# A change to a kernel

A Trainium2 kernel in Tile for eight cores. Each change is traced through the code before it is run; then its result is given, and at the end why.

## The inputs

From the reference program:

~~~python
D_MODEL = 1024
BATCH = 1
SEQ = 256
DEPTH = 4
N_MIXERS = 4
D_FF = 2816
EPS = 1e-6
MASK_VALUE = -1e30
DIL_PATTERNS = ((128, 1), (512, 4), (2048, 16))
N_GROUPS_A = len(DIL_PATTERNS)
HEADS_PER_GROUP = 8
HEAD_DIM_A = 64
ATTN_WIDTH = HEADS_PER_GROUP * HEAD_DIM_A
BAND_BLOCK = 64
CONV_WIDTH = 31
FOURIER_GROUPS = 4
FOURIER_GROUP_DIM = D_MODEL // FOURIER_GROUPS
GLA_HEADS = 4
GLA_DK = D_MODEL // 2
GLA_DV = D_MODEL
GLA_HEAD_K = GLA_DK // GLA_HEADS
GLA_HEAD_V = GLA_DV // GLA_HEADS
GLA_GATE_RANK = 16
GLA_TAU = 16.0
GLA_CHUNK = 64
N_ATTN_LAYERS = (DEPTH + 3) // 4
N_CONV_LAYERS = (DEPTH + 2) // 4
N_FOURIER_LAYERS = (DEPTH + 1) // 4
N_GLA_LAYERS = DEPTH // 4
kernel_name = "hybrid_interleaved_bidir_encoder"
F32 = jnp.float32
_drawn_inputs = setup_float32
def setup_float32(seed: int = 0) -> dict:
    key = jax.random.key(0)
    ks = iter(jax.random.split(key, 32))
    def nrm(shape, fan_in):
        return jax.random.normal(next(ks), shape, F32) * (fan_in ** -0.5)
    def gain(shape):
        return 1.0 + 0.02 * jax.random.normal(next(ks), shape, F32)
    def bias(shape, scale=0.02):
        return scale * jax.random.normal(next(ks), shape, F32)
    D = D_MODEL
    return {
        "x": jax.random.normal(next(ks), (BATCH, SEQ, D), F32),
        "norm_g": gain((DEPTH, 3, D)),
        "final_norm_g": gain((D,)),
        "ffn_w1": nrm((DEPTH, 2, D, D_FF), D),
        "ffn_w3": nrm((DEPTH, 2, D, D_FF), D),
        "ffn_w2": nrm((DEPTH, 2, D_FF, D), D_FF),
        "attn_w_qkv": nrm((N_ATTN_LAYERS, D, N_GROUPS_A * 3 * ATTN_WIDTH), D),
        "attn_w_o": nrm((N_ATTN_LAYERS, ATTN_WIDTH, D), ATTN_WIDTH),
        "conv_w_pw1": nrm((N_CONV_LAYERS, D, 2 * D), D),
        "conv_b_pw1": bias((N_CONV_LAYERS, 2 * D)),
        "conv_w_dw": nrm((N_CONV_LAYERS, CONV_WIDTH, D), CONV_WIDTH),
        "conv_b_dw": bias((N_CONV_LAYERS, D)),
        "conv_ln_g": gain((N_CONV_LAYERS, D)),
        "conv_ln_b": bias((N_CONV_LAYERS, D)),
        "conv_w_pw2": nrm((N_CONV_LAYERS, D, D), D),
        "conv_b_pw2": bias((N_CONV_LAYERS, D)),
        "fnet_w": nrm((N_FOURIER_LAYERS, D, D), D),
        "fnet_b": bias((N_FOURIER_LAYERS, D)),
        "gla_w_in": nrm((N_GLA_LAYERS, D, 2 * GLA_DK + 2 * GLA_DV), D),
        "gla_w_a1": nrm((N_GLA_LAYERS, 2, D, GLA_GATE_RANK), D),
        "gla_w_a2": nrm((N_GLA_LAYERS, 2, GLA_GATE_RANK, GLA_DK), GLA_GATE_RANK),
        "gla_b_a": bias((N_GLA_LAYERS, 2, GLA_DK), 0.1),
        "gla_norm_g": gain((N_GLA_LAYERS, GLA_DV)),
        "gla_w_o": nrm((N_GLA_LAYERS, GLA_DV, D), GLA_DV),
    }
def setup_float32(seed=0):
    import zlib
    import numpy as np
    out = dict(_drawn_inputs(seed))
    spreads = {}
    factors = {'final_norm_g': 2.773,
     'conv_b_pw1': 4.027,
     'conv_ln_g': 4.01,
     'conv_ln_b': 4.43,
     'conv_b_pw2': 2.822,
     'fnet_b': 3.279,
     'gla_b_a': 3.538,
     'gla_norm_g': 8.0}
    for name, (base, spread) in spreads.items():
        noise = np.random.default_rng([zlib.crc32(name.encode()), seed]).standard_normal(out[name].shape)
        drawn = base * np.exp(spread * noise) if base else spread * noise
        out[name] = __import__('jax').numpy.asarray(drawn.astype(out[name].dtype))
    for name, factor in factors.items():
        out[name] = (out[name] * factor).astype(out[name].dtype)
    return out
def setup_inputs():
    return {k: jnp.asarray(v).astype(jnp.bfloat16) for k, v in setup_float32(0).items()}
~~~

## The kernel

This version passes the check below. Parts that the changes do not touch are left out, as marked.

~~~python
import numpy as np
import ml_dtypes
from concourse import mybir
import concourse.bass as bass
BF = mybir.dt.bfloat16
F32 = mybir.dt.float32
U8 = mybir.dt.uint8
ACT = mybir.ActivationFunctionType
ALU = mybir.AluOpType
AX = mybir.AxisListType
GROUPS = [list(range(8))]
EPS = 1e-6
GO = [0, 2, 1]
FT = [(0, 128), (128, 128), (256, 96)]
def input_shard_spec():
    A = ("core_a", "core_b", "hbm")
    H = ("core_a", "core_b")
    return {
        "ffn_w1": (None, None, None, A),
        "ffn_w3": (None, None, None, A),
        "ffn_w2": (None, None, A, None),
        "attn_w_o": (None, A, None),
# ... lines 23 to 35 left out
def _slopes():
    s = np.exp2(-8.0 * np.arange(1, 25, dtype=np.float64) / 24).astype(np.float32)
    hi = s.astype(ml_dtypes.bfloat16).astype(np.float32)
    both = np.stack([hi, s - hi], axis=-1).reshape(3, 8, 2).transpose(1, 0, 2).reshape(8, 1, 6)
    return np.ascontiguousarray(np.broadcast_to(both, (8, 128, 6))).astype(np.float32)
def _dist():
    i = np.arange(256)[:, None]
    j = np.arange(256)[None, :]
    dist = np.abs(i - j)
    out = np.zeros((128, 2, 3, 256), dtype=np.float32)
    valid = [dist <= 64, (dist % 4) == 0, (dist % 16) == 0]
    for g in range(3):
        b = np.where(valid[g], -dist, -1e33)
        for t in range(2):
            out[:, t, g] = b[t * 128 : t * 128 + 128]
    return out.astype(ml_dtypes.bfloat16).reshape(128, 6 * 256)
def _dft():
    k = np.arange(256)
    ang = 2 * np.pi * ((k[:, None] * k[None, :]) % 256) / 256
    c = np.cos(ang) / 16
    s = np.sin(ang) / 16
    out = np.stack([c, s, -s])
    out = out.reshape(3, 2, 128, 256).transpose(2, 0, 1, 3)
    return np.ascontiguousarray(out).astype(ml_dtypes.bfloat16)
def _gla_masks():
    j = np.arange(128)[:, None]
    i = np.arange(128)[None, :]
    same = (j // 64) == (i // 64)
    return np.stack([same & (j <= i), same & (j > i)], axis=1).astype(np.uint8)
def kernel(tc, ins, outs):
    nc = tc.nc
    V, S, T, P, SP = nc.vector, nc.scalar, nc.tensor, nc.gpsimd, nc.sync
# ... lines 68 to 79 left out
    ):
        PB = {"up": 3, "y": 2, "m": 3}
        def bk(tag, name=None, dt=F32, n=512):
            return ps.tile([128, n], dt, tag=tag, bufs=PB[tag], name=name or tag)
# ... lines 84 to 86 left out
        def gate(inst, after):
            if after is not None:
                tc.add_manual_dep(
                    inst.ins, after.ins.name,
                    mybir.DependencyInfo(mybir.DependencyClass.Sync, mybir.DependencyReason.DATA),
                    reason="paced load")
        def load(dst, src, after=None):
            i = SP.dma_start(out=dst, in_=src)
            gate(i, after)
            return i
        mms, clock = [], [0.0]
        def MM(o, w, x, start, stop):
            m = T.matmul(o, w, x, start=start, stop=stop, skip_group_check=True)
            clock[0] += x.shape[-1] / 2000.0
            mms.append((clock[0], m))
            return m
        def anchor(inst, us):
            clock[0] += us
            mms.append((clock[0], inst))
        def idle(us):
            clock[0] += us
        def cost(ap):
            n = 1
            for d in ap.shape:
                n *= d
            run = ap.shape[-1] * 2
            return n * 2 / 330e3 * (2 if run < 512 else 1) + 0.1
        def halves(p, least):
            n = p[0].shape[1]
            if cost(p[1]) < least or n % 2:
                return [p]
            return [(p[0][:, a : a + n // 2], p[1][:, a : a + n // 2]) for a in (0, n // 2)]
        def paced(pieces, lo=0.0, hi=0.95, fine=True):
            pieces = [q for p in pieces for q in halves(p, 0.5 if fine else 1.0)]
            cs = [cost(p[1]) for p in pieces]
            done, k = 0.0, 0
            for p, c in zip(pieces, cs):
                f = lo + (hi - lo) * done / sum(cs)
                done += c
                while mms[k][0] < f * clock[0] and k < len(mms) - 1:
                    k += 1
                load(p[0], p[1], mms[k][1])
            mms.clear()
            clock[0] = 0.0
        def warm(n):
            w = bk("m", "warm")
            for _ in range(n):
                T.matmul(w[:, 0:128], ones[:], ones[:], start=True, stop=True, skip_group_check=True)
        feed = []
        def drip(n, inst):
            for _ in range(min(n, len(feed))):
                p = feed.pop(0)
                load(p[0], p[1], inst)
        def follow(inst, first):
            tc.add_manual_dep(
                inst.ins, first.ins.name,
                mybir.DependencyInfo(mybir.DependencyClass.NoSync, mybir.DependencyReason.DATA),
                reason="send order")
        def now(pieces):
            for p in pieces:
                load(p[0], p[1])
        ident = wp.tile([128, 128], BF, name="ident")
        ones = wp.tile([128, 128], BF, name="ones")
        V.memset(ones[:], 1.0 / 1024)
        mones = wp.tile([128, 1], BF, name="mones")
        V.memset(mones[:], -1.0 / 1024)
        xs = wp.tile([128, 2, 1024], BF, name="xs", tag="sh1")
        vec0 = wp.tile([8, 128], BF, name="vec0")
        vec1 = wp.tile([16, 128], BF, name="vec1")
        xo = wp.tile([128, 2, 128], BF, name="xo")
# ... lines 157 to 161 left out
        def load_ffn(n):
            l, k = n // 2, n % 2
            w1 = fw.tile([128, 8, 352], BF, name="w1")
            w3 = fw.tile([128, 8, 352], BF, name="w3")
            w2 = fw.tile([128, 3, 1024], BF, name="w2")
            s1 = ins["ffn_w1"][l, k].rearrange("(c p) f -> p c f", p=128)
            s3 = ins["ffn_w3"][l, k].rearrange("(c p) f -> p c f", p=128)
            ffw[n] = (w1, w3, w2)
            out = []
            for c in range(0, 8, 2):
                out.append((w1[:, c : c + 2], s1[:, c : c + 2]))
                out.append((w3[:, c : c + 2], s3[:, c : c + 2]))
            for c in range(3):
                r = min(128, 352 - c * 128)
                out.append((w2[:r, c, :], ins["ffn_w2"][l, k, c * 128 : c * 128 + r]))
            ld[n] = out
            return out
        now(load_ffn(0)[:8])
        load(xs[:, 1, :], ins["x"][0, 128:256, :])
        now(ld[0][8:])
        load(xo[:], ins["x"][0].rearrange("(t p) (r d) -> r p t d", p=128, d=128)[bass.ds(pid, 1)][0])
        slope = wp.tile([128, 6], F32, name="slope")
# ... lines 184 to 186 left out
        vec2 = wp.tile([64, 128], BF, name="vec2")
        VO = {}
        def load_vecs():
            out = []
            r = 0
            def put(nm, n, src):
                nonlocal r
                VO[nm] = r
                out.append((vec2[r : r + n, :], src))
                r += n
            put("wdw", 31, ins["conv_w_dw"][0])
            bp = ins["conv_b_pw1"].rearrange("o (t r p) -> r (o t) p", t=2, p=128)
            put("bpw1", 2, bp[bass.ds(pid, 1)].rearrange("r t p -> (r t) p"))
            put("bdw", 1, ins["conv_b_dw"][:, :])
            put("lng", 1, ins["conv_ln_g"][:, :])
            put("lnb", 1, ins["conv_ln_b"][:, :])
            put("bpw2", 1, ins["conv_b_pw2"][:, :])
            put("fb", 1, ins["fnet_b"][:, :])
            put("ba", 2, ins["gla_b_a"][0])
            put("gn", 1, ins["gla_norm_g"][:, :])
            return out
        dist = wp.tile([128, 6, 256], BF, name="dist", tag="sh2")
        sdiag = wp.tile([128, 6, 128], BF, name="sdiag")
        wqkv = wp.tile([128, 8, 576], BF, name="wqkv", tag="sh3")
        wo = wp.tile([64, 1024], BF, name="wo", tag="sh4")
        def load_attn():
            out = []
            src = ins["attn_w_qkv"][0].rearrange("(c p) (t r d) -> r t p c d", p=128, r=8, d=64)
            order = [0, 3, 1, 4, 6, 7, 2, 5, 8]
            for n, t in enumerate(order):
                out.append((wqkv[:, :, n * 64 : n * 64 + 64], src[bass.ds(pid, 1), t][0]))
            for t in range(2):
                out.append((dist[:, t * 3 : t * 3 + 3, :], c_dist[:, t * 768 : t * 768 + 768].rearrange("p (a b) -> p a b", b=256)))
            out.append((wo[:], ins["attn_w_o"][0]))
            return out
        wpw1 = wp.tile([128, 8, 256], BF, name="wpw1", tag="sh1")
        wpw2 = wp.tile([128, 8, 128], BF, name="wpw2")
        def load_conv():
            out = []
            src = ins["conv_w_pw1"][0].rearrange("(c p) (t r d) -> r t p c d", p=128, r=8, d=128)
            for t in range(2):
                out.append((wpw1[:, :, t * 128 : t * 128 + 128], src[bass.ds(pid, 1), t][0]))
            src = ins["conv_w_pw2"][0].rearrange("(c p) d -> p c d", p=128)
            for c in range(0, 8, 4):
                out.append((wpw2[:, c : c + 4], src[:, c : c + 4]))
            return out
        wf = wp.tile([128, 8, 128], BF, name="wf")
        dft = wp.tile([128, 3, 2, 256], BF, name="dft")
        def load_four():
            out = []
            src = ins["fnet_w"][0].rearrange("(c p) d -> p c d", p=128)
            for c in range(0, 8, 4):
                out.append((wf[:, c : c + 4], src[:, c : c + 4]))
            for i in range(3):
                out.append((dft[:, i], c_dft[:, i]))
            four.extend(out)
            return out
        gw = wp.tile([128, 8, 640], BF, name="gw", tag="sh3")
        ga1 = wp.tile([128, 8, 32], BF, name="ga1")
        ga2 = wp.tile([32, 256], BF, name="ga2")
        gwo = wp.tile([128, 1024], BF, name="gwo", tag="sh4")
        gmask = wp.tile([128, 2, 128], U8, name="gmask")
        def load_gla():
# ... lines 250 to 252 left out
            for n, t in enumerate(idx):
                for c in range(0, 8, 4):
                    out.append((gw[:, c : c + 4, n * 128 : n * 128 + 128], src[bass.ds(t, 1), :, c : c + 4][0]))
            for d in range(2):
                out.append((ga1[:, :, d * 16 : d * 16 + 16], ins["gla_w_a1"][0, d].rearrange("(c p) r -> p c r", p=128)))
                out.append((ga2[d * 16 : d * 16 + 16, d * 128 : d * 128 + 128], ins["gla_w_a2"][0, d]))
            out.append((gwo[:], ins["gla_w_o"][0]))
            out.append((gmask[:], c_mask[:, :, :]))
            lg_.extend(out)
            return out
        V.memset(ga2[:], 0.0)
        ones256 = wp.tile([128, 1], BF, name="ones256")
        V.memset(ones256[:], 1.0 / 256)
        mhalf = wp.tile([128, 2], F32, name="mhalf")
        V.memset(mhalf[:], -0.5)
        identf = wp.tile([128, 128], F32, name="identf")
        HALF = range(2)
        gcol = wp.tile([128, 8], F32, name="gcol")
        gown = wp.tile([128, 2, 13], F32, name="gown")
        hT, ssq, h = [None, None], [None, None], [None, None]
        for t in HALF:
            ssq[t] = ac.tile([128, 8], F32, tag=f"ssq{t}", name=f"ssq{t}")
            V.memset(ssq[t][:], EPS / 7.0)
        def initial(t):
            hT[t] = ac.tile([128, 8, 128], BF, tag=f"hT{t}", name=f"hT{t}")
            xq = ac.tile([128, 1024], BF, name="xq", bufs=1)
            def square():
                S.activation(xq[:], xs[:, t, :], ACT.Square, scale=1.0 / 32.0, accum_out=ssq[t][:, 0:1])
            if t == 0:
                square()
            pts = [bk(("y", "m")[t], "xps", BF, 1024) for _ in range(2)]
            for c in range(8):
                T.transpose(pts[c // 4][:, (c % 4) * 128 : (c % 4) * 128 + 128], xs[:, t, c * 128 : c * 128 + 128], ident[:])
            yield
            if t == 0:
                pt = bk("m", "gps", BF, 1024)
                T.transpose(pt[:, 0:8], vec0[:], ident[0:8, 0:8])
                V.tensor_copy(gcol[:], pt[:, 0:8])
                warm(5)
            for cc in range(4):
                V.tensor_scalar(hT[t][:, cc, :], pts[0][:, cc * 128 : cc * 128 + 128], gcol[:, cc : cc + 1], None, op0=ALU.mult)
                c = cc + 4
                S.activation(hT[t][:, c, :], pts[1][:, cc * 128 : cc * 128 + 128], ACT.Copy, scale=gcol[:, c : c + 1])
            if t == 0:
                V.tensor_copy(identf[:], ident[:])
            yield
            if t == 1:
                square()
            yield
        def own_state():
            pt = bk("m", "ops", BF, 1024)
            T.transpose(pt[:, 0:13], vec1[0:13, :], ident[0:13, 0:13])
            V.tensor_copy(gown[:, 0, :], pt[:, 0:13])
            V.tensor_scalar(gown[:, 1, :], pt[:, 0:13], 0.5, None, op0=ALU.mult)
            pt = bk("m", "xops", BF, 1024)
            for t in HALF:
                T.transpose(pt[:, t * 128 : t * 128 + 128], xo[:, t, :], ident[:])
            for t in HALF:
                h[t] = ac.tile([128, 128], F32, name=f"h{t}")
                V.tensor_copy(h[t][:], pt[:, t * 128 : t * 128 + 128])
        def own_g(n, half=0):
            return gown[:, half, n : n + 1]
        def rcol(parts):
            rc = ac.tile([128, 1], F32, name="rc", bufs=4)
            V.reduce_sum(rc[:], parts, AX.X)
            powed[0] = P.tensor_tensor(rc[:], rc[:], mhalf[:, 0:1], ALU.pow)
            return rc
        def brow(cols, name="rs", dt=F32):
            n = cols.shape[1]
            bp = bk("m", "bp")
            for i in range(n):
                MM(bp[:, i * 128 : i * 128 + 128], cols[:, i : i + 1].to_broadcast([128, 128]), identf[:], True, True)
            rs = ac.tile([128, n, 128], dt, name=name)
            S.copy(rs[:], bp[:, 0 : n * 128].rearrange("p (n s) -> p n s", n=n))
            return rs
        pending, early, fillers, sent, powed = [], [], [], [None], [None]
        def fill(n):
            for _ in range(min(n, len(fillers))):
                fillers.pop(0)()
        def slot(part=2):
            if pending:
                for _ in range(part):
                    if next(pending[0], None) is None:
                        pending.clear()
                        break
        def scaled(base, gi):
            hp = ac.tile([128, 128], F32, name="hp", bufs=4)
            V.tensor_scalar(hp[:], base, own_g(gi), None, op0=ALU.mult)
            return hp
        def send_state(cc, t, src, scale, base, hp, gi, sems, dst, sqd):
            hg = ac.tile([128, 128], BF, name="hg", bufs=4)
            V.scalar_tensor_tensor(hg[:], src, own_g(gi, int(scale == 0.5)), hp[:], op0=ALU.mult, op1=ALU.add)
            hn = ac.tile([128, 128], F32, tag=f"h{t}", name=f"h{t}")
            V.scalar_tensor_tensor(hn[:], src, scale, base, op0=ALU.mult, op1=ALU.add)
            sq = ac.tile([128, 128], BF, name="sq", bufs=4)
            S.activation(sq[:], hn[:], ACT.Square)
            i1 = cc.remote_dma_broadcast_einops(dst[:], hg[:], remote_sem=sems[0], repeat="R p f -> S p R f")
            sent[0] = cc.last_trigger
            yield 2
            sp = bk("m", "ss")
            MM(sp[:, 0:1], sq[:], ones[:, 0:1], True, True)
            so = ac.tile([128, 1], F32, name="so", bufs=4)
# ... lines 355 to 359 left out
        def out_tiles(t):
            dst = ac.tile([128, 8, 128], BF, tag=f"hT{t}", name=f"hT{t}")
            sqd = ac.tile([128, 8], F32, tag=f"ssq{t}", name=f"ssq{t}")
            return dst, sqd
        def evac(t, ys, rc=None):
            y = ac.tile([128, 8, 128], BF, tag=f"ys{t}", name=f"ys{t}")
            if rc is None:
                V.tensor_copy(y[:, 0:4, :], ys[0][:].rearrange("p (c s) -> p c s", c=4))
                S.copy(y[:, 4:8, :], ys[1][:].rearrange("p (c s) -> p c s", c=4))
                return y
            V.tensor_scalar(y[:, 0:4, :], ys[0][:].rearrange("p (c s) -> p c s", c=4), rc, None, op0=ALU.mult)
            S.activation(y[:, 4:8, :], ys[1][:].rearrange("p (c s) -> p c s", c=4), ACT.Copy, scale=rc)
            return y
        def reduce_send(t, y, scale, gi):
            z = ac.tile([128, 8, 128], BF, tag=f"z{t}", name=f"z{t}")
# ... lines 375 to 387 left out
        def last_send(cc, t, z, dst, sqd):
            pt = bk("m", "hps")
            MM(pt[:, 0:128], h[t][:], identf[:], True, True)
            hr = ac.tile([128, 128], F32, name="hr")
# ... lines 392 to 396 left out
            hn = ac.tile([128, 128], F32, name="hnr")
            V.scalar_tensor_tensor(hn[:], sm[:, 0:128], 0.5, hr[:], op0=ALU.mult, op1=ALU.add)
            hg = ac.tile([128, 128], BF, name="hgr")
            V.tensor_tensor(hg[:], hn[:], grow[:], ALU.mult)
            sq = ac.tile([128, 128], BF, name="sq", bufs=4)
            so = ac.tile([128, 1], F32, name="so", bufs=4)
# ... lines 403 to 410 left out
        grow = wp.tile([128, 128], F32, name="grow")
        def final_row():
            pt = bk("m", "gps2")
            MM(pt[:, 0:128], gown[:, 0, 12:13].to_broadcast([128, 128]), identf[:], True, True)
            S.copy(grow[:], pt[:, 0:128])
        def start(gen):
            next(gen)
            pending.append(gen)
        def direct_send(t, src, base, hp, gi):
            dst, sqd = out_tiles(t)
            with tc.collective(replica_groups=GROUPS, shared_outs=[dst[:], sqd[:]], sems=2, stream=f"s{t}") as cc:
                yield from send_state(cc, t, src, 1.0, base, hp, gi, cc.sems, dst, sqd)
        def out_mm(w, x, tag="y"):
            ys = [bk(tag, "y"), bk(tag, "y")]
            for d in range(2):
                MM(ys[d][:], x, w[:, d * 512 : d * 512 + 512], True, True)
            return ys
        def out_proj(t, ys, rc, scale, gi, w0=14, w1=16):
            y = evac(t, ys, rc)
            if t == 1:
                warm(w0)
                slot(1)
                warm(w1)
                slot()
            start(reduce_send(t, y, scale, gi))
        def ffn(gi, nl):
            w1, w3, w2 = ffw.pop(nl)
            def up_half(t, fi, cs):
                f0, fn = FT[fi]
                for c in cs:
                    MM(ups[fi][:fn, 0:128], w1[:, c, f0 : f0 + fn], hT[t][:, c, :], c == 0, c == 7)
                    MM(ups[fi][:fn, 128:256], w3[:, c, f0 : f0 + fn], hT[t][:, c, :], False, c == 7)
            def scale_up(fi):
                f0, fn = FT[fi]
                tt = ac.tile([128, 2, 128], BF, name="tt", bufs=4)
                if fi == 2:
                    for i in range(2):
                        V.tensor_tensor(tt[:fn, i, :], ups[fi][:fn, i * 128 : i * 128 + 128], rs[:fn, 0, :], ALU.mult)
                else:
                    V.tensor_tensor(tt[:fn], ups[fi][:fn, 0:256].rearrange("p (a s) -> p a s", a=2),
                                    rs[:fn].to_broadcast([fn, 2, 128]), ALU.mult)
                sg = ac.tile([128, 128], BF, name="sg", bufs=4)
                S.activation(sg[:fn], tt[:fn, 0, :], ACT.Silu)
                return tt, sg
            def gate_up(fi, tt, sg):
                fn = FT[fi][1]
                V.tensor_tensor(act[:fn, fi, :], sg[:fn], tt[:fn, 1, :], ALU.mult)
            def down(fi):
                f0, fn = FT[fi]
                for d in range(2):
                    MM(ys[d][:], act[:fn, fi, :], w2[:fn, fi, d * 512 : d * 512 + 512], fi == 0, fi == 2)
            for t in HALF:
                act = ac.tile([128, 3, 128], BF, name="act")
# ... lines 464 to 470 left out
                else:
                    up_half(t, 0, range(8))
                    cut = 6 if t else 3 if early else 1 if nl == 5 else 6
                    while early:
                        early.pop(0)()
                    up_half(t, 1, range(cut))
                    rs = brow(rc[:])
# ... lines 478 to 488 left out
                ys = [bk("y"), bk("y")]
                down(0)
                slot()
                gate_up(2, *s2)
                if nl == 0 and t == 0:
                    next(x1)
                fill(8)
                down(1)
                down(2)
                y = evac(t, ys)
                if nl == 0 and t == 0:
                    next(x1)
                    own_state()
                start(reduce_send(t, y, 0.5, gi))
                if nl == 0 and t == 0:
                    for q in range(6):
                        V.tensor_scalar(sdiag[:, q, :], ident[:], slope[:, q : q + 1], None, op0=ALU.mult)
        def attention(gi):
            with tc.sbuf_pool(name="mp_attn", bufs=2, reuse_waits="tile") as mp:
                sps = [[bk("up", "s00"), bk("up", "s01")], [bk("y", "s10"), bk("y", "s11")]]
                def sreg(t, o):
                    return sps[t][o // 2][:, (o % 2) * 256 : (o % 2) * 256 + 256]
                def put_bias(t):
                    for o, g in enumerate(GO):
                        for q in range(2):
                            MM(sreg(t, o), sdiag[:, g * 2 + q, :], dist[:, t * 3 + g, :], q == 0 and o != 1, False)
                qk = mp.tile([128, 4, 256], BF, name="qk", bufs=1)
                vs = mp.tile([128, 2, 192], BF, name="vs", bufs=1)
                def project(t):
                    put_bias(t)
                    s = slice(t * 128, t * 128 + 128)
                    rc = rcol(ssq[t][:])
                    ab = bk("m", "ab")
                    for c in range(8):
                        for i in range(2):
                            MM(ab[:, i * 128 : i * 128 + 128], wqkv[:, c, i * 128 : i * 128 + 128], hT[t][:, c, :], c == 0 and i == 0, c == 7)
                    rs = brow(rc[:])
                    r = rs[:, 0, :]
                    V.scalar_tensor_tensor(qk[:, 0, s], ab[:, 0:128], 0.125, r, op0=ALU.mult, op1=ALU.mult)
                    V.tensor_tensor(qk[:, 1, s], ab[:, 128:256], r, ALU.mult)
                    if t == 0:
                        slot(1)
                    cd = bk("m", "cd")
                    for c in range(8):
                        for i in range(2):
                            MM(cd[:64, i * 128 : i * 128 + 128], wqkv[:, c, 256 + i * 64 : 320 + i * 64], hT[t][:, c, :], c == 0 and i == 0, c == 7)
                    if t == 1:
                        vals(t, rc)
                    V.scalar_tensor_tensor(qk[:64, 2, s], cd[:64, 0:128], 0.125, r[:64], op0=ALU.mult, op1=ALU.mult)
                    V.tensor_tensor(qk[:64, 3, s], cd[:64, 128:256], r[:64], ALU.mult)
                    if t == 0:
                        slot()
                        vals(t, rc)
                def vals(t, rc):
                    vp = bk("m", "vp")
                    for c in range(8):
                        MM(vp[:, 0:192], hT[t][:, c, :], wqkv[:, c, 384:576], c == 0, c == 7)
                    S.activation(vs[:, t, :], vp[:, 0:192], ACT.Copy, scale=rc[:])
                project(0)
                S.preload_act_table_set("exp_and_others")
                project(1)
                for t in HALF:
                    for o, g in enumerate(GO):
                        lo, hi, a = ((0, 64, 0), (64, 128, 0), (0, 64, 2))[g]
                        MM(sreg(t, o), qk[lo:hi, a, t * 128 : t * 128 + 128], qk[lo:hi, a + 1, :], False, True)
                warm(27)
                mx, pr, sm, rls, pT, tp, op, oT = ([None, None] for _ in range(8))
                for t in HALF:
                    mx2 = mp.tile([128, 2], F32, name="mx2")
                    anchor(V.reduce_max(mx2[:, 0:1], sps[t][0][:], AX.X, negate=True), 1.0)
                    anchor(V.reduce_max(mx2[:, 1:2], sps[t][1][:, 0:256], AX.X, negate=True), 0.4)
                    mx[t] = mp.tile([128, 1], F32, name="mx")
                    V.tensor_tensor(mx[t][:], mx2[:, 0:1], mx2[:, 1:2], ALU.min)
                def exps(t):
                    pr[t] = mp.tile([128, 768], BF, name="pr")
                    sm[t] = mp.tile([128, 2], F32, name="smx")
                    anchor(S.activation(pr[t][:, 0:512], sps[t][0][:], ACT.Exp, bias=mx[t][:], accum_out=sm[t][:, 0:1]), 0.6)
                    S.activation(pr[t][:, 512:768], sps[t][1][:, 0:256], ACT.Exp, bias=mx[t][:], accum_out=sm[t][:, 1:2])
                def inverse(t):
                    rl = mp.tile([128, 1], F32, name="rl")
                    V.tensor_tensor(rl[:], sm[t][:, 0:1], sm[t][:, 1:2], ALU.add)
                    V.reciprocal(rl[:], rl[:])
                    rls[t] = rl
                def flip(t):
                    tp[t] = [bk("m", "tp0"), bk("m", "tp1")]
                    for k in range(6):
                        MM(tp[t][k // 3][:, (k % 3) * 128 : (k % 3) * 128 + 128], pr[t][:, k * 128 : k * 128 + 128], ident[:], True, True)
                def flip_out(t):
                    pT[t] = mp.tile([128, 768], BF, name="pT")
                    V.tensor_copy(pT[t][:, 0:384], tp[t][0][:, 0:384])
                    if t == 0:
                        V.tensor_copy(pT[t][:, 384:768], tp[t][1][:, 0:384])
                    else:
                        S.copy(pT[t][:, 384:768], tp[t][1][:, 0:384])
                def values(t):
                    op[t] = bk("up", "op")
                    for k in range(6):
                        g, jt = GO[k // 2], k % 2
                        MM(op[t][:64, 0:128], vs[:, jt, g * 64 : g * 64 + 64], pT[t][:, k * 128 : k * 128 + 128], k == 0, k == 5)
                    oT[t] = mp.tile([64, 128], BF, name="oT")
                    V.tensor_copy(oT[t][:], op[t][:64, 0:128])
                exps(0)
                exps(1)
                flip(0)
                warm(5)
                flip_out(0)
                inverse(0)
                inverse(1)
                values(0)
                flip(1)
                flip_out(1)
                out_proj(0, out_mm(wo, oT[0][:]), rls[0][:], 1.0, gi)
                values(1)
                warm(6)
                out_proj(1, out_mm(wo, oT[1][:], "up"), rls[1][:], 1.0, gi, 14, 14)
                warm(12)
                S.preload_act_table_set("silu_and_others")
                early.append(lambda: slot(1))
        vcol = wp.tile([128, 64], F32, name="vcol")
        diag = wp.tile([128, 31, 128], BF, name="diag", tag="sh2")
        hbg = wp.tile([128, 1], F32, name="hbg")
        def prep_vecs():
            pt = bk("m", "vps", BF, 1024)
            T.transpose(pt[:, 0:41], vec2[0:41, :], ident[0:41, 0:41])
            V.tensor_copy(vcol[:, 0:41], pt[:, 0:41])
            def one(k):
                if k % 2:
                    S.activation(diag[:, k, :], ident[:], ACT.Copy, scale=vcol[:, k : k + 1])
                else:
                    V.tensor_scalar(diag[:, k, :], ident[:], vcol[:, k : k + 1], None, op0=ALU.mult)
            for k in range(31):
                fillers.append(lambda k=k: one(k))
            o = VO["bpw1"] + 1
            V.tensor_scalar(hbg[:], vcol[:, o : o + 1], 0.5, None, op0=ALU.mult)
        def vc(nm, i=0):
            return vcol[:, VO[nm] + i : VO[nm] + i + 1]
        wab = wp.tile([128, 8, 256], BF, name="wab")
        def prep_four(units):
            for u in units:
                pt = bk("m", "abp")
                for cs in range(2):
                    for kc in range(2):
                        MM(pt[:, cs * 128 : cs * 128 + 128], dft[:, cs, kc, (u % 2) * 128 : (u % 2) * 128 + 128],
                           wf[:, u // 2 * 2 + kc, :], kc == 0, kc == 1)
                S.copy(wab[:, u, :], pt[:, 0:256])
        zpad = wp.tile([128, 286], BF, name="zpad")
        V.memset(zpad[:], 0.0)
        def conv(gi):
            with tc.sbuf_pool(name="mp_conv", bufs=2, reuse_waits="tile") as mp:
                cv, zc, zq, zb, hb, zst, zT, var, ms = ([None, None] for _ in range(9))
                def glu(t):
# ... lines 640 to 645 left out
                    ct = mp.tile([128, 2, 128], F32, name="ct")
                    V.tensor_tensor(ct[:, 1, :], up[:, 128:256], rs[:, 0, :], ALU.mult)
                    th = mp.tile([128, 128], F32, name="th")
# ... lines 649 to 652 left out
                def taps(t, a, b, ks, first):
                    for k in ks:
                        MM(cv[t][:, a:b], diag[:, k, :], zpad[:, k + t * 128 + a : k + t * 128 + b], first and k == 0, k == 30)
                def biased(t):
                    zb[t] = mp.tile([128, 128], BF, name="zb")
                    S.activation(zb[t][:], cv[t][:, 0:128], ACT.Identity, bias=vc("bdw"))
                    zq[t] = mp.tile([128, 128], BF, name="zq")
                    S.activation(zq[t][:], cv[t][:, 0:128], ACT.Square, bias=vc("bdw"))
                def stats(t):
                    zst[t] = mp.tile([128, 8, 3], F32, name="zst")
                    with tc.collective(replica_groups=GROUPS, shared_outs=[zst[t][:]], sems=1, stream=f"s{t}") as cc:
# ... lines 664 to 667 left out
                        so = mp.tile([128, 3], F32, name="zso")
# ... lines 669 to 671 left out
                    zc[t] = mp.tile([128, 128], F32, name="zc")
                    V.tensor_scalar(zc[t][:], cv[t][:, 0:128], vc("bdw"), None, op0=ALU.add)
                    return cc.last_trigger
                def moments(t):
                    ms[t] = mp.tile([128, 3], F32, name="ms")
                    V.reduce_sum(ms[t][:], zst[t][:].rearrange("p r k -> p k r"), AX.X)
                    var[t] = mp.tile([128, 1], F32, name="var")
                    V.scalar_tensor_tensor(var[t][:], ms[t][:, 0:1], ms[t][:, 2:3], ms[t][:, 1:2], op0=ALU.mult, op1=ALU.add)
                    V.tensor_scalar(var[t][:], var[t][:], 0.0, EPS, op0=ALU.max, op1=ALU.add)
                    P.tensor_tensor(var[t][:], var[t][:], mhalf[:, 0:1], ALU.pow)
                zn = [None, None]
                def center(t):
                    rows = bk("m", "lnr")
                    MM(rows[:, 0:128], ms[t][:, 0:1].to_broadcast([128, 128]), identf[:], True, True)
                    zn[t] = mp.tile([128, 128], F32, name="zn")
                    V.tensor_tensor(zn[t][:], zc[t][:], rows[:, 0:128], ALU.subtract)
                def norm(t):
                    rows = bk("m", "lnr")
                    MM(rows[:, 0:128], var[t][:].to_broadcast([128, 128]), identf[:], True, True)
                    V.tensor_tensor(zn[t][:], zn[t][:], rows[:, 0:128], ALU.mult)
                    za = mp.tile([128, 128], BF, name="za")
                    S.activation(za[:], zn[t][:], ACT.Silu, bias=vc("lnb"), scale=vc("lng"))
                    zT[t] = mp.tile([128, 8, 128], BF, name="zT")
                    hb[t] = mp.tile([128, 128], F32, name="hb2")
                    V.tensor_scalar(hb[t][:], h[t][:], vc("bpw2"), None, op0=ALU.add)
                    return za
                def gather(t, za):
                    with tc.collective(replica_groups=GROUPS, shared_outs=[zT[t][:]], sems=1, stream=f"s{t}") as cc:
                        i1 = cc.remote_dma_broadcast_einops(zT[t][:], za[:], remote_sem=cc.sems[0], repeat="R p f -> S p R f")
                        cc.wait_inc(cc.sems[0], i1, acquire=[zT[t][:]])
                    return cc.last_trigger
                def project(t):
                    pw = bk("m", "pw")
                    for c in range(8):
                        MM(pw[:, 0:128], wpw2[:, c, :], zT[t][:, c, :], c == 0, c == 7)
                    return direct_send(t, pw[:, 0:128], hb[t][:], hp[t], gi)
# ... lines 708 to 718 left out
                idle(1.0)
                taps(0, 113, 128, range(31), False)
                biased(0)
                cv[1] = bk("y", "cv")
                taps(1, 0, 128, range(12), True)
                paced(feed[:8], 0.05)
                del feed[:8]
                drip(2, stats(0))
                taps(1, 0, 128, range(12, 31), False)
                moments(0)
                biased(1)
                center(0)
                drip(1, stats(1))
                za = norm(0)
                drip(1, gather(0, za))
                hp[0] = scaled(hb[0][:], gi)
                prep_four(range(3, 6))
# ... lines 736 to 739 left out
                next(s0)
                t0 = sent[0]
                z1 = norm(1)
                prep_four(range(6, 8))
# ... lines 744 to 746 left out
                follow(t1, t0)
                drip(3, t1)
                warm(14)
                def second():
                    s1 = project(1)
                    next(s1)
                    follow(sent[0], powed[0])
                    drip(2, sent[0])
                    pending.append(s1)
                early.append(second)
        def fourier(gi):
            with tc.sbuf_pool(name="mp_four", bufs=2, reuse_waits="tile") as mp:
                vs = mp.tile([128, 2, 256], BF, name="fvs", bufs=1)
                hb, hp, rc, fo = ([None, None] for _ in range(4))
                for t in HALF:
# ... lines 762 to 771 left out
                    hb[t] = mp.tile([128, 128], F32, name="hb2")
# ... lines 773 to 782 left out
                next(g)
                drip(1, sent[0])
                warm(8)
                next(g, None)
                g = direct_send(1, fo[1][:, 0:128], hb[1][:], hp[1], gi)
                next(g)
                warm(8)
                pending.append(g)
        msk = wp.tile([128, 128], F32, name="msk")
        msx = wp.tile([128, 130], F32, name="msx")
# ... lines 793 to 795 left out
        def gla(gi):
            with tc.sbuf_pool(name="mp_gla", bufs=2, reuse_waits="tile") as mp:
                K16, QS = 1.0 / 16.0, 128.0 ** -0.5
                ops, vs, sr, ew, pm, ks, sm4, rc_, r_, lr_, qk_, zp_, rp_, vp_, qp_, sl_, rs_, cx, lx, qi = ([None, None] for _ in range(20))
                def nc4(x):
                    return x.rearrange("p (n c) -> p n c", c=64)
                def project(t):
                    rc = rc_[t]
                    lr = bk("m", "lr")
                    for c in range(8):
                        MM(lr[:32, 0:128], ga1[:, c, :], hT[t][:, c, :], c == 0, c == 7)
                    qp = bk("up", "qkp")
                    def some(cs):
                        for c in cs:
                            for i in range(2):
                                MM(qp[:, i * 128 : i * 128 + 128], gw[:, c, i * 128 : i * 128 + 128], hT[t][:, c, :], c == 0 and i == 0, c == 7)
                    some(range(4))
                    if t == 0:
                        warm(4)
                    rs = brow(rc[:])
                    some(range(4, 6))
                    if t == 0:
                        warm(4)
                        slot(1)
                    rs_[t] = rs
                    r_[t] = r = rs[:, 0, :]
                    lrs = mp.tile([32, 128], BF, name="lrs")
                    V.tensor_tensor(lrs[:], lr[:32, 0:128], r[:32], ALU.mult)
                    if t == 0:
                        slot()
                    zp_[t] = zp = bk("m", "zp")
                    for d in HALF:
                        MM(zp[:, d * 128 : d * 128 + 128], ga2[:, d * 128 : d * 128 + 128], lrs[:], True, True)
                    some(range(6, 8))
                    qp_[t] = qp
                def queries(t):
                    qk_[t] = mp.tile([128, 2, 128], F32, name="gqk")
                    V.tensor_tensor(qk_[t][:], qp_[t][:, 0:256].rearrange("p (a s) -> p a s", a=2), rs_[t][:].to_broadcast([128, 2, 128]), ALU.mult)
                def values(t, cs=range(8)):
                    if cs[0] == 0:
                        vp_[t] = bk("y", "gvp")
                    for c in cs:
                        MM(vp_[t][:, 0:256], hT[t][:, c, :], gw[:, c, 256:512], c == 0, c == 7)
                def gate_mm(t):
                    rp = bk("up", "grp")
                    for c in range(8):
                        MM(rp[:, 0:128], gw[:, c, 512:640], hT[t][:, c, :], c == 0, c == 7)
                    return rp
                def gate(t, rp):
                    rp_[t] = mp.tile([128, 128], F32, name="grr")
                    V.tensor_tensor(rp_[t][:], rp[:, 0:128], r_[t], ALU.mult)
                def gate_act(t):
                    a = mp.tile([128, 128], F32, name="gra")
                    m = mp.tile([128, 128], F32, name="grm")
                    sr[t] = mp.tile([128, 128], F32, name="gsr")
# ... lines 851 to 862 left out
                def logs(t):
                    zp = zp_[t]
                    z = mp.tile([128, 2, 128], F32, name="gz")
                    az = mp.tile([128, 2, 128], F32, name="gaz")
                    zm = mp.tile([128, 2, 128], F32, name="gzm")
# ... lines 868 to 877 left out
                def diffs(t, az, zm):
                    lg = mp.tile([128, 128], F32, name="glg")
                    V.tensor_tensor(lg[:], zm[:, 0], az[:, 0], ALU.subtract)
                    V.tensor_tensor(lx[t][:, :, 1:65], nc4(az[:, 1]), nc4(zm[:, 1]), ALU.subtract)
                    return lg
                def decay(t, lg):
                    cum = mp.tile([128, 128], F32, name="gcum")
                    df = mp.tile([128, 2, 128], F32, name="gdf")
                    sl = mp.tile([128, 2, 2, 2], F32, name="gsl")
                    ew[t] = e = mp.tile([128, 2, 2, 128], F32, name="ge")
                    ops[t] = o = mp.tile([128, 2, 2, 128], BF, name="gops")
                    c0, x4, xl = nc4(cum[:]), cx[t][:, :, 0:64], cx[t][:, :, 64:65]
                    V.tensor_tensor_scan(cum[:], msk[:], lg[:], 0.0, op0=ALU.mult, op1=ALU.add)
                    drip(2, V.tensor_tensor_scan(cx[t][:].rearrange("p n c -> p (n c)"), msx[:], lx[t][:].rearrange("p n c -> p (n c)"), 0.0, op0=ALU.mult, op1=ALU.add))
                    yield
                    V.tensor_tensor(nc4(df[:, 0, :]), c0, c0[:, :, 31:32].to_broadcast([128, 2, 64]), ALU.subtract)
# ... lines 894 to 897 left out
                    for d in HALF:
                        i = S.activation(e[:, 0, d], df[:, d], ACT.Exp, scale=K16)
                    drip(2, i)
                    yield
                    for i in (1, 0):
                        drip(1, V.tensor_tensor(o[:, i], e[:, i], qk_[t][:, i : i + 1, :].to_broadcast([128, 2, 128]), ALU.mult))
                    yield
                    P.tensor_copy(sl[:, 0], c0[:, :, 31:64:32])
                    P.tensor_tensor(sl[:, 1, :, 0:1], x4[:, :, 32:33], xl, ALU.subtract)
                    P.tensor_scalar(sl[:, 1, :, 1:2], xl, -1.0, None, op0=ALU.mult)
                    sm4[t] = mp.tile([128, 2, 2, 2], F32, name="gsm")
                    S.activation(sm4[t][:], sl[:], ACT.Exp, scale=K16)
                    yield
                def keys(t):
                    kt = bk("m", "gkt", BF, 1024)
                    for d in HALF:
                        T.transpose(kt[:, d * 128 : d * 128 + 128], ops[t][:, 1, d, :], ident[:])
                    ks[t] = mp.tile([128, 2, 128], BF, name="gks")
                    S.copy(ks[t][:], kt[:, 0:256].rearrange("p (a b) -> p a b", b=128))
                def scores():
                    sp = [bk("m", "gsp"), bk("m", "gsp")]
                    for t in HALF:
                        for d in HALF:
                            MM(sp[t][:, d * 128 : d * 128 + 128], ops[t][:, 1, d, :], ops[t][:, 0, d, :], True, True)
                    return sp
                def masked(sp):
                    for d in HALF:
                        for t in HALF:
                            V.copy_predicated(pm[t][:], gmask[:, d, :], sp[t][:, d * 128 : d * 128 + 128])
                sb = mp.tile([128, 2, 3, 256], BF, name="gsb", bufs=1)
                us = {}
                def update(d, step, tag, eng):
# ... lines 930 to 935 left out
                    if step:
                        us[d, step] = mp.tile([128, 256], F32, name=f"gust{d}{step}", bufs=1)
# ... lines 938 to 943 left out
                def state(d, step):
                    nck = (step, 3 - step)[d]
                    V.scalar_tensor_tensor(sb[:, d, step, :], sb[:, d, step - 1, :], sm4[nck // 2][:, d, nck % 2, 1:2], us[d, step][:], op0=ALU.mult, op1=ALU.add)
                def across(t):
                    qi[t] = mp.tile([128, 2, 2, 64], BF, name="gqi")
                    for d, nl in (((0, 1), (1, 0), (1, 1)), ((0, 0), (0, 1), (1, 0)))[t]:
                        q, w = ops[t][:, 0, d, nl * 64 : nl * 64 + 64], sm4[t][:, d, nl, 0:1]
                        if t == 0:
                            P.tensor_scalar(qi[t][:, d, nl, :], q, w, None, op0=ALU.mult)
                        else:
                            S.activation(qi[t][:, d, nl, :], q, ACT.Copy, scale=w)
                def values_out(t):
                    vs[t] = mp.tile([128, 256], BF, name="gvs")
                    S.activation(vs[t][:], vp_[t][:, 0:256], ACT.Copy, scale=rc_[t][:])
                S.preload_act_table_set("natural_log_exp_and_others")
                rc_[0] = rcol(ssq[0][:])
                gns = mp.tile([128, 1], F32, name="gns", bufs=1)
                V.tensor_scalar(gns[:], vc("gn"), QS, None, op0=ALU.mult)
                for t in HALF:
                    cx[t] = mp.tile([128, 2, 65], F32, name="gcx")
                    lx[t] = mp.tile([128, 2, 65], F32, name="glx")
                    V.memset(lx[t][:, :, 0:1], 0.0)
                    pm[t] = mp.tile([128, 128], BF, name="gpm")
# ... lines 967 to 1004 left out
                next(g0)
                next(g1)
                state(0, 1)
                update(1, 0, "up", S)
                update(1, 1, "y", V)
                across(0)
                update(0, 2, "up", S)
                sp = scores()
                for g in (g0, g1, g0, g1):
                    next(g)
                across(1)
                next(g0)
                next(g1)
                state(1, 1)
                state(1, 2)
                state(0, 2)
                masked(sp)
                warm(18)
                op, ro, og = [None, None], [None, None], [None, None]
                def outputs(t):
                    op[t] = bk("up", "gop")
                    for hf in range(2):
                        MM(op[t][:, hf * 128 : hf * 128 + 128], vs[t][:, hf * 128 : hf * 128 + 128], pm[t][:], True, False)
                        mm = []
                        for nck in (2 * t, 2 * t + 1):
                            if nck > 0:
                                mm.append((0, nck - 1, nck % 2))
                            if nck < 3:
                                mm.append((1, 2 - nck, nck % 2))
                        for i, (d, step, nl) in enumerate(mm):
                            MM(op[t][:, hf * 128 + nl * 64 : hf * 128 + nl * 64 + 64], sb[:, d, step, hf * 128 : hf * 128 + 128],
                               qi[t][:, d, nl, :], False, i == len(mm) - 1 or mm[i + 1][2] != nl)
                o2 = [mp.tile([128, 2, 128], BF, name="go2") for _ in HALF]
                so = bk("m", "gso")
                def squares(t):
                    S.activation(o2[t][:], op[t][:, 0:256].rearrange("p (a s) -> p a s", a=2), ACT.Square)
                outputs(0)
                outputs(1)
                squares(0)
                squares(1)
                warm(9)
                for t in HALF:
                    for hf in range(2):
                        MM(so[:, t : t + 1], o2[t][:, hf, :], ones256[:], hf == 0, hf == 1)
                for t in HALF:
                    og[t] = mp.tile([128, 128], BF, name="gog")
                    V.scalar_tensor_tensor(og[t][:], op[t][:, 0:128], gns[:], sr[t][:], op0=ALU.mult, op1=ALU.mult)
                sob = mp.tile([128, 2], F32, name="gsob")
                V.tensor_scalar(sob[:], so[:, 0:2], QS * QS, EPS, op0=ALU.mult, op1=ALU.add)
                P.tensor_tensor(sob[:], sob[:], mhalf[:], ALU.pow)
                out_proj(0, out_mm(gwo, og[0][:]), sob[:, 0:1], 1.0, gi)
                out_proj(1, out_mm(gwo, og[1][:], "up"), sob[:, 1:2], 1.0, gi, 16, 14)
                S.preload_act_table_set("silu_and_others")
                early.append(lambda: slot(1))
                final_row()
        warm(29)
        for _ in initial(0):
            pass
        ffn(1, 0)
        paced(load_attn(), 0.0, 0.85, False)
        attention(2)
        paced(load_ffn(1) + load_ffn(2)[:4] + load_vecs(), 0.0, 0.85, False)
        prep_vecs()
        ffn(3, 1)
        cl = load_conv()
        paced(ld[2][4:] + cl[:2], 0.0, 0.95, False)
        ffn(4, 2)
        paced(cl[2:] + load_four() + load_ffn(3)[:2])
        feed.extend(ld[3][2:] + load_ffn(4)[:4])
        conv(5)
        mms.clear()
        clock[0] = 0.0
        ffn(6, 3)
        paced(feed + ld[4][2:] + load_ffn(5)[:4], 0.1)
        ffn(7, 4)
        paced(ld[5][4:] + load_ffn(6)[:4])
        feed.clear()
        feed.extend(ld[6][4:])
        fourier(8)
        mms.clear()
        clock[0] = 0.0
        ffn(9, 5)
        paced(feed + load_gla()[:4], 0.1)
        feed.clear()
        ffn(10, 6)
        paced(lg_[4:], 0.0)
        feed.extend(load_ffn(7))
        gla(11)
        assert not feed
        ffn(12, 7)
        warm(20)
        slot(1)
        slot()
        fo = ac.tile([128, 2, 8, 128], BF, name="fo", bufs=1)
        for t in HALF:
            rc = rcol(ssq[t][:])
            V.tensor_scalar(fo[:, t, 0:6, :], hT[t][:, 0:6, :], rc[:], None, op0=ALU.mult)
            S.activation(fo[:, t, 6:8, :], hT[t][:, 6:8, :], ACT.Copy, scale=rc[:])
            SP.dma_start(out=out[0, t * 128 : t * 128 + 128, :], in_=fo[:, t].rearrange("p r d -> p (r d)"))
~~~

## The check

Each version is built for the chip and then run in the instruction-level simulator with its race detector on. The run must end, and the outputs must be finite and agree with the reference within bounds. A version can fail by a data race, a semaphore race, a deadlock, NaN or inf, wrong values, a read of memory that it has not written, or a refusal by the build. The simulator fills memory that was never written with NaN and refuses most reads of bytes that still belong to an earlier tile. Tile gives a tile its slot at its first write; tiles of one tag take their slots in the order in which the code first writes them, while other ready work may be reordered; a deadlock over slots is found when the kernel is built.

## Change 1, to the kernel above

~~~diff
--- before.py
+++ after.py
@@ -545,6 +545,7 @@
                         MM(vp[:, 0:192], hT[t][:, c, :], wqkv[:, c, 384:576], c == 0, c == 7)
                     S.activation(vs[:, t, :], vp[:, 0:192], ACT.Copy, scale=rc[:])
                 project(0)
+                drip(1, sent[0])
                 S.preload_act_table_set("exp_and_others")
                 project(1)
                 for t in HALF:
@@ -1061,9 +1062,11 @@
         for _ in initial(0):
             pass
         ffn(1, 0)
-        paced(load_attn(), 0.0, 0.85, False)
+        la = load_attn()
+        feed.append(la.pop())
+        paced(la, 0.0, 0.85, False)
         attention(2)
-        paced(load_ffn(1) + load_ffn(2)[:4] + load_vecs(), 0.0, 0.85, False)
+        paced(load_ffn(1) + load_ffn(2)[:4] + load_vecs(), 0.2, 0.88, False)
         prep_vecs()
         ffn(3, 1)
         cl = load_conv()
~~~

### Trace

1. Hunks in order.
 - Hunk 1 adds `drip(1, sent[0])` in `attention`, between `project(0)` and the Exp table preload. It touches `feed`, the SP queue and whichever tile the popped piece names.
 - Hunk 2a binds `la = load_attn()`, moves `la.pop()` into `feed`, and paces the rest. The popped piece is the last one appended, `(wo[:], ins["attn_w_o"][0])`; `wo` is [64, 1024] BF with tag `sh4`.
 - Hunk 2b changes the window of the second `paced` from (0.0, 0.85) to (0.2, 0.88).

2. Contents of `la`: 9 `wqkv` pieces, 2 `dist` pieces, 1 `wo` piece, 12 in all. `pop()` removes the twelfth. `feed` is created empty by `feed = []`, and nothing printed before `attention(2)` appends to it. So `feed` holds one tuple and `drip(1, ...)` runs `min(1, 1) = 1` trip, calling `load(wo[:], src, sent[0])`. `feed` is then empty, before `feed.extend(ld[3][2:] + load_ffn(4)[:4])` ahead of `conv`, so conv's `feed[:8]` counts are unchanged: 9 + 4 = 13 pieces, of which 8 are paced and the rest dripped. Could another `drip` take the piece first? The printed drips lie in conv, fourier and gla, all traced later.

3. Is `sent[0]` set at that point? It starts as `[None]`, and `send_state` sets it with `sent[0] = cc.last_trigger`. With None, `gate` returns for `after is None`, so even that case would load ungated rather than fail. In `ffn(1, 0)` two generators are started through `start(reduce_send(t, y, 0.5, gi))`. `reduce_send`'s body is left out; whether t=1's send has been traced depends on how many yields the slots consume. `project(0)` calls `slot(1)` and then `slot()`, advancing the pending generator by up to three steps. So `sent[0]` is a trigger of t=0 or t=1 of the ffn send, and in either case an instruction already traced. A dependency on an earlier instruction points backwards.

4. Can the gate form a cycle? The `wo` DMA waits for the trigger, and SP issues in order, so later SP loads wait behind it. The trigger depends on t=1's reduce data from ffn and on remote peers. Those peers' sends need their own ffn weights, whose `ffw[0]` loads were traced earlier on SP, as were the attention pieces, paced on ffn matmuls. Does the trigger need any SP load traced after `wo`? Everything after is `load_ffn(1)`, `load_ffn(2)[:4]` and `vec2`, first used in `prep_vecs` and `ffn(3, 1)`, after attention's outputs. No edge leads back. Across cores, each one's trigger needs the same earlier phase of the others, so no circle closes there.

5. Who writes `wo` before its first read? The read is `out_proj(0, out_mm(wo, oT[0][:]), ...)`, traced after both `project` calls, `exps` and `values(0)`. The write is now traced after `project(0)`, before that read, so Tile records RAW and the matmul waits for the DMA. The same bytes and source are used: [64, 1024] from the attention output weight shard, 64 rows when the 512-row weight is cut eight ways.

6. Does the slot order on tag `sh4` change? `wo` and `gwo` share it. `gwo` is first written by `load_gla`'s piece, paced by `paced(lg_[4:], 0.0)` long after attention. Thus `wo` still precedes `gwo`, and `gwo` takes the slot after `wo`'s matmul readers. `wqkv`/`gw` on `sh3` and `dist`/`diag` on `sh2` keep their order; `dist`'s two pieces remain in the first `paced` call.

7. `paced` for 11 pieces: `halves` uses `least` 1.0. `wo` is 64·1024·2/330e3 + 0.1, about 0.5, so it was never split. The sum `sum(cs)` shrinks by 0.5, shifting anchors a little later; `k` is bounded by `k < len(mms) - 1`. `mms` is then cleared, as before. `drip` uses no `mms`, so attention's list is unaffected.

8. Second window: f runs from 0.2 up to below 0.88. Anchors are matmuls or the four or so anchored vector/scalar operations of attention, all traced before this `paced`. Could a late load meet a slot wait whose release needs SP? `w1`, `w3`, `w2` for layers 1 and 2 come from `fw`, whose bufs line is left out. Their write order is unchanged, and any release is by ffn(0)'s matmuls, which precede attention. `ffn(3, 1)` then reads through tracked RAW edges, merely later. `load_vecs` still runs before `prep_vecs` and fills `vec2`.

9. Engine legality: the added instruction is a plain bf16 copy DRAM to SBUF issued from SP, which the Trainium skill's DMA page gives as the simple load case on the hardware descriptor path. No cast, no PSUM. The sync edge from a trigger is the form used by `drip(2, sent[0])` in conv and `drip(1, sent[0])` in fourier; here the trigger's issuing engine differs from SP's, or matches it earlier in order, so the wait is backward either way.

10. Weighing: the riskiest new access is the `wo` load gated on a remote-send trigger, and its first read in `out_mm(wo, oT[0][:])` is traced afterwards. That is closed by `drip(1, sent[0])` standing ahead of `exps`, with no SP load behind it needed by the trigger. Left-out `reduce_send` leaves a small doubt about which trigger is held. The forecast is a pass.

Verdict before the run: it passes the check (chance of passing: 88 in 100).

### Result

The version passed the check.

## Why change 1 passed

A near version read memory that it had not written, or went out of bounds:

~~~text
concourse.bass_interp.WorkerFailure: Worker process crashed during simulation: 3 (exit code 1), 4 (exit code 1), 5 (exit code 1), 6 (exit code 1), 7 (exit code 1), 8 (exit code 1)
Worker 3 raised RuntimeError: Attempt to read data for sbuf tensor wo_147 (id: 21) accessed memory that's uninitialized
(The other workers' errors are in this exception's `raised`, and on stderr.)
~~~

From that version to this one:

~~~diff
--- before.py
+++ after.py
@@ -546,4 +546,5 @@
                     S.activation(vs[:, t, :], vp[:, 0:192], ACT.Copy, scale=rc[:])
                 project(0)
+                drip(1, sent[0])
                 S.preload_act_table_set("exp_and_others")
                 project(1)
@@ -1063,7 +1064,8 @@
         ffn(1, 0)
         la = load_attn()
-        paced(la[:-1], 0.0, 0.85, False)
+        feed.append(la.pop())
+        paced(la, 0.0, 0.85, False)
         attention(2)
-        paced(la[-1:] + load_ffn(1) + load_ffn(2)[:4] + load_vecs(), 0.2, 0.88, False)
+        paced(load_ffn(1) + load_ffn(2)[:4] + load_vecs(), 0.2, 0.88, False)
         prep_vecs()
         ffn(3, 1)
~~~

The fragile place is the load of `wo`. Tile takes its dependencies from the order in which the code issues instructions, so a read waits only for writes issued before it. The reader is the matmul in `out_mm(wo, oT[0][:])`, late in `attention`.

Here `la.pop()` takes the twelfth piece, `(wo[:], ins["attn_w_o"][0])`, into the empty `feed`. `drip(1, sent[0])`, right after `project(0)`, pops it and calls `load`. That puts the write ahead of the reader in code order, so the matmul waits for the DMA. The gate is on an instruction already traced, and no SP load traced after `wo` is printed as needed by that trigger.

The near version has no such `drip`. It paces `la[:-1]` before `attention(2)` and puts `la[-1:]` in the `paced` call after it, so `wo` is read before anything has written it. The message names exactly that: "sbuf tensor wo_147" and "uninitialized". It does not name the reading instruction; likely it is the `out_mm` matmul for t = 0. In the original kernel `paced(load_attn(), 0.0, 0.85, False)` stood before `attention(2)` and protected the same read.

On a chip. No chip run of this version is shown, and a pass in the simulator leaves that open.

The trace in hindsight. The forecast was right. Step 5 decided it: the `wo` write is traced before `out_proj(0, out_mm(wo, oT[0][:]), ...)`; step 2 supplied the count, 9 + 2 + 1 = 12 pieces with `wo` last, and an empty `feed`. Step 8 is false in "the four or so anchored vector/scalar operations of attention": two `reduce_max` and one Exp are anchored for each of two halves, six in all. Step 4 is false in "Everything after is `load_ffn(1)`, `load_ffn(2)[:4]` and `vec2`, first used in `prep_vecs` and `ffn(3, 1)`": the pieces of `load_ffn(2)` are first read in `ffn(4, 2)`, and the loads of all later layers stand behind `wo` as well. Nothing turned on either, since all those readers come after `attention`. Steps 3 and 4 rested on the left-out `reduce_send` for which trigger `sent[0]` holds, and step 9 guessed at the trigger's engine. The pass settles the doubt about a cycle through that gate for this build.

To carry over. When a weight load is moved out of a prefetch list that ran before a layer, find the line that now issues it and check that it comes, in code order, before the layer's first matmul that reads that tile.
